# A change to a kernel

A Trainium2 kernel in Tile. Each change is traced through the code before it is run; then its result is given, and at the end why.

## The inputs

From the reference program:

~~~python
D_MODEL = 2048
BATCH = 1
SEQ = 256
DEPTH = 1
MIX_WIDTH = D_MODEL
ATTN_WIDTH = MIX_WIDTH // 2
POOL_WIDTH = MIX_WIDTH - ATTN_WIDTH
N_DIFF_HEADS = 8
DIFF_HEAD_DIM = ATTN_WIDTH // N_DIFF_HEADS // 2
DIFF_V_DIM = 2 * DIFF_HEAD_DIM
POOL_WINDOWS = (2, 4, 8, 16)
N_POOL_GROUPS = len(POOL_WINDOWS)
POOL_GROUP_DIM = POOL_WIDTH // N_POOL_GROUPS
IN_WIDTH = 3 * ATTN_WIDTH + POOL_WIDTH
N_EXPERT_GROUPS = 4
EXPERTS_PER_GROUP = 8
N_EXPERTS = N_EXPERT_GROUPS * EXPERTS_PER_GROUP
TOP_K_FINE = 2
D_FF_EXPERT = D_MODEL // 4
Q_BLOCK = 128
RMS_EPS = 1e-6
NEG_INF = -1e30
kernel_name = "hymba_diffattn_pool_hmoe_block"
_drawn_inputs = setup_inputs
def setup_inputs(seed: int = 0) -> dict:
    key = jax.random.key(seed)
    ks = jax.random.split(key, 20)
    f32 = jnp.float32
    L, D = DEPTH, D_MODEL
    def nrm(k, shape, scale):
        return jax.random.normal(k, shape, f32) * scale
    return {
        "x": jax.random.normal(ks[0], (BATCH, SEQ, D), f32),
        "norm1_g": 1.0 + nrm(ks[1], (L, D), 0.02),
        "w_in": nrm(ks[2], (L, D, IN_WIDTH), D ** -0.5),
        "lambda_q1": nrm(ks[3], (L, DIFF_HEAD_DIM), 0.1),
        "lambda_k1": nrm(ks[4], (L, DIFF_HEAD_DIM), 0.1),
        "lambda_q2": nrm(ks[5], (L, DIFF_HEAD_DIM), 0.1),
        "lambda_k2": nrm(ks[6], (L, DIFF_HEAD_DIM), 0.1),
        "subln_g": 1.0 + nrm(ks[7], (L, DIFF_V_DIM), 0.02),
        "pool_w": nrm(ks[8], (L, N_POOL_GROUPS, POOL_GROUP_DIM, POOL_GROUP_DIM), POOL_GROUP_DIM ** -0.5),
        "pool_scale": 1.0 + nrm(ks[9], (L, POOL_WIDTH), 0.1),
        "w_out": nrm(ks[10], (L, MIX_WIDTH, D), MIX_WIDTH ** -0.5),
        "norm2_g": 1.0 + nrm(ks[11], (L, D), 0.02),
        "w_coarse": nrm(ks[12], (L, D, N_EXPERT_GROUPS), D ** -0.5),
        "b_coarse": nrm(ks[13], (L, N_EXPERT_GROUPS), 0.01),
        "w_fine": nrm(ks[14], (L, N_EXPERT_GROUPS, D, EXPERTS_PER_GROUP), D ** -0.5),
        "b_fine": nrm(ks[15], (L, N_EXPERT_GROUPS, EXPERTS_PER_GROUP), 0.01),
        "w_gate": nrm(ks[16], (L, N_EXPERTS, D, D_FF_EXPERT), D ** -0.5),
        "w_up": nrm(ks[17], (L, N_EXPERTS, D, D_FF_EXPERT), D ** -0.5),
        "w_down": nrm(ks[18], (L, N_EXPERTS, D_FF_EXPERT, D), D_FF_EXPERT ** -0.5),
        "final_norm_g": 1.0 + nrm(ks[19], (D,), 0.02),
    }
def setup_inputs(seed=0):
    import zlib
    import numpy as np
    out = dict(_drawn_inputs(seed))
    spreads = {}
    factors = {'lambda_q2': 54.732,
     'subln_g': 3.14,
     'b_coarse': 30.129,
     'b_fine': 13.991,
     'final_norm_g': 8.466,
     'norm2_g': 3.24}
    for name, (base, spread) in spreads.items():
        noise = np.random.default_rng([zlib.crc32(name.encode()), seed]).standard_normal(out[name].shape)
        drawn = base * np.exp(spread * noise) if base else spread * noise
        out[name] = __import__('jax').numpy.asarray(drawn.astype(out[name].dtype))
    for name, factor in factors.items():
        out[name] = (out[name] * factor).astype(out[name].dtype)
    return out
~~~

## The kernel

This version passes the check below. Parts that the changes do not touch are left out, as marked.

~~~python
import math
from contextlib import ExitStack
import concourse.bass as bass
import concourse.tile as tile
from concourse import mybir
from concourse.masks import make_identity
from concourse._compat import with_exitstack
F32 = mybir.dt.float32
F32R = mybir.dt.float32r
BF16 = mybir.dt.bfloat16
I32 = mybir.dt.int32
AF = mybir.ActivationFunctionType
OP = mybir.AluOpType
AX = mybir.AxisListType
P = 128
T = 2
S = 256
D = 2048
KT = D // P
NCK = 512
NH = 8
HD = 64
VD = 128
NG = 4
EG = 8
NE = NG * EG
FF = 512
NR = NG + NE
C = 32
EB = P // C
EPS = 1e-6
GU_ORDER = ([(h, m) for h in range(2) for m in range(2)], [(h, m) for m in range(2) for h in range(2)])
WINDOWS = (2, 4, 8, 16)
LAM_INIT = 0.8 - 0.6 * math.exp(-0.3 * 0)
N1, N2, N3 = 4, 3, 1
UN = 4096
AHEAD = 3
@with_exitstack
def hybrid_block(ctx: ExitStack, tc: tile.TileContext, x, xT, par, lam4d, rbias, w_in, pool_w, w_out, w_out_b,
                 w_gate, w_up, w_down, out):
    nc = tc.nc
    SB = lambda name, side, bufs=1: tc.tile_pool(name=name, bufs=bufs, side=side, reuse_waits="tile")
    const = ctx.enter_context(SB("const", "left"))
    wpool = ctx.enter_context(SB("wpool", "left"))
    mpool = ctx.enter_context(SB("mpool", "left"))
# ... lines 46 to 48 left out
    def PS(name):
        return psum.enter_context(tc.tile_pool(name=name, bufs=4, space=bass.MemoryType.PSUM, reuse_waits="tile"))
# ... lines 51 to 53 left out
    def bank(name):
        return psB.tile([P, 512], F32, tag="b", name=name)
    def wunit(name):
        return wpool.tile([P, UN], F32, tag="w", name=name, bufs=N1)
    pv = const.tile([P, 4 * KT + KT * NR + 9], F32, name="par")
# ... lines 59 to 63 left out
    xv = x[0].rearrange("(t p) d -> t p d", p=P)
# ... lines 65 to 81 left out
    for j in range(4):
        xr = front.tile([P, 4, S], F32, tag="t4", name=f"xraw{j}", bufs=4)
# ... lines 84 to 102 left out
    lam4 = front.tile([P, 4, HD], F32, name="lam4")
    nc.sync.dma_start(lam4, lam4d[None].to_broadcast([P, 4, HD]))
    rb = const.tile([P, NR], F32, name="rb")
    nc.sync.dma_start(rb, rbias.to_broadcast([P, NR]))
    ones_b = const.tile([P, P], BF16, name="ones_b")
    nc.vector.memset(ones_b, 1.0)
    zero_b = front.tile([P, NCK], BF16, tag="k1", name="zero_b")
    nc.vector.memset(zero_b, 0.0)
    def keep_warm(rhs, n, name):
        pw_ = bank(name)
        for _ in range(n):
            nc.tensor.matmul(pw_[:, 0:rhs.shape[-1]], ones_b, rhs, start=True, stop=True)
    keep_warm(zero_b, 10, "warm0")
    nc.scalar.activation(const.tile([P, 1], F32, tag="root", name="exp0", bufs=2), ones_b[:, 0:1], AF.Exp)
    ident = const.tile([P, P], F32, name="ident")
    make_identity(nc, ident)
    ip = front.tile([P, 3 * P], I32, name="ip")
    negd = front.tile([P, 3 * P], F32, name="negd")
# ... lines 121 to 126 left out
    ones = const.tile([P, P], F32, name="ones")
    nc.vector.memset(ones, 1.0)
    tri_b = const.tile([P, P], BF16, name="tri_b")
    nc.vector.tensor_scalar(tri_b, ip[:, 0:P], 0.0, None, op0=OP.is_ge)
    iota_s = const.tile([P, EB, C], F32, name="iota_s")
    nc.gpsimd.iota(iota_s, pattern=[[0, EB], [1, C]], base=1, channel_multiplier=0,
                   allow_small_or_imprecise_dtypes=True)
    low = const.tile([P, EG, EG], F32, name="low")
# ... lines 135 to 137 left out
    iota_m = const.tile([P, NG], F32, name="iota_m")
    nc.gpsimd.iota(iota_m, pattern=[[1, NG]], base=-NG, channel_multiplier=0,
                   allow_small_or_imprecise_dtypes=True)
    sel = const.tile([P, C], F32, name="sel")
# ... lines 142 to 144 left out
    def rsqrt(pool, dst, ssq, n, tag):
        shp = list(ssq.shape)
        a = pool.tile(shp, F32, tag=tag + "a", name=tag + "a")
        nc.vector.tensor_scalar(a, ssq, 1.0 / n, EPS, op0=OP.mult, op1=OP.add)
        h = pool.tile(shp, I32, tag=tag + "h", name=tag + "h")
        nc.vector.tensor_scalar(h, a.bitcast(I32), 1, None, op0=OP.logical_shift_right)
        nc.vector.tensor_scalar(dst.bitcast(I32), h, -1.0, float(0x5F3759DF), op0=OP.mult, op1=OP.add)
        q = pool.tile(shp, F32, tag=tag + "q", name=tag + "q")
        for _ in range(3):
            nc.vector.tensor_mul(q, dst, dst)
            nc.vector.scalar_tensor_tensor(q, q, -0.5, a, op0=OP.mult, op1=OP.mult)
            nc.vector.scalar_tensor_tensor(dst, q, 1.5, dst, op0=OP.add, op1=OP.mult)
    def rsqrt_of(dst, a, tag):
        q = const.tile(list(a.shape), F32, tag=tag + "q", name=tag + "q", bufs=2)
        nc.scalar.activation(q, a, AF.Sqrt)
        nc.vector.reciprocal(dst, q)
        nc.vector.tensor_mul(q, dst, dst)
        nc.vector.scalar_tensor_tensor(q, q, -0.5, a, op0=OP.mult, op1=OP.mult)
        nc.vector.scalar_tensor_tensor(dst, q, 1.5, dst, op0=OP.add, op1=OP.mult)
    def load_root(after):
        nc.scalar.activation(const.tile([P, 1], F32, tag="root", name="root", bufs=2), after, AF.Sqrt, scale=0.0)
    xhi = [front.tile([P, 8, S], F32R, name=f"xhi{i}") for i in range(2)]
    xlo = [front.tile([P, 8, S], F32R, name=f"xlo{i}") for i in range(2)]
    def split_x(k):
        hi, xk = xhi[k // 8][:, k % 8, :], xraw[k // 4][:, k % 4, :]
        nc.scalar.activation(hi, xk, AF.Copy, scale=g1[:, k:k + 1])
        nc.vector.scalar_tensor_tensor(xlo[k // 8][:, k % 8, :], xk, g1[:, k:k + 1], hi.bitcast(F32),
                                       op0=OP.mult, op1=OP.subtract)
    mhi = [mpool.tile([P, 8, S], F32R, tag="m", name=f"mhi{i}", bufs=4) for i in range(2)]
    mlo = [mpool.tile([P, 8, S], F32R, tag="m", name=f"mlo{i}", bufs=4) for i in range(2)]
    accs = {}
# ... lines 176 to 178 left out
    def split(s_):
        c, jj, i = steps[s_]
        if c not in chunks:
            chunks[c] = load_chunk(c)
        u = chunks[c][jj]
        k = u.shape[1] // 4
        hi, lo = (stage.tile([P, NCK], F32R, tag=n, name=f"{n}{s_}", bufs=AHEAD + 1)
                  .rearrange("p (k n) -> p k n", k=k) for n in ("whi", "wlo"))
        w = u[:, i * k:i * k + k, :]
        nc.scalar.copy(hi, w)
        nc.vector.tensor_sub(lo, w, hi.bitcast(F32))
        parts[s_] = hi, lo
    def multiply(s_):
        c, jj, i = steps[s_]
        whi, wlo = parts.pop(s_)
        ks, n = whi.shape[1:]
        first, last = s_ == start[c], s_ == start[c + 1] - 1
        if first:
            accs[c] = [psA.tile([P, NCK], F32, tag="acc", name=f"acc{c}_{t}")[:, 0:n] for t in range(2)]
        for kk in range(ks):
            k = (4 * orders[c][jj] + i) * ks + kk
            st, sp = first and kk == 0, last and kk == ks - 1
            ahi, alo = ((v[k // 8][:, k % 8, :] for v in (xhi, xlo)) if c < 8 else
                        (v[k // 8][:, k % 8, :] for v in (mhi, mlo)))
            if c < 2 or c >= 8:
                for t in range(T):
                    tp = slice(t * P, (t + 1) * P)
                    nc.tensor.matmul(accs[c][t], ahi[:, tp], whi[:, kk, :], start=st, stop=False)
                    nc.tensor.matmul(accs[c][t], ahi[:, tp], wlo[:, kk, :], start=False, stop=False)
                    nc.tensor.matmul(accs[c][t], alo[:, tp], whi[:, kk, :], start=False, stop=sp)
            else:
                for ct in range(4):
                    o = accs[c][ct // 2][:, ct % 2 * S:ct % 2 * S + S]
                    wh, wl = whi[:, kk, ct * P:(ct + 1) * P], wlo[:, kk, ct * P:(ct + 1) * P]
                    for l, r, b, e in ((wh, ahi, st and ct % 2 == 0, False), (wh, alo, False, False),
                                       (wl, ahi, False, sp)):
                        nc.tensor.matmul(o, l, r, start=b, stop=e, skip_group_check=True)
    along = [[] for _ in range(len(steps) + 1)]
    def at(step):
        def add(f):
            along[step].append(f)
            return f
        return add
    ssq1 = const.tile([P, T], F32, name="ssq1")
    ssq1p = const.tile([P, T, 4], F32, name="ssq1p")
    rstd1 = const.tile([P, T], F32, name="rstd1")
    rrow = front.tile([P, S], F32, name="rrow")
    rrow2 = rrow[:, None, :].to_broadcast([P, 2, S])
    nlam = const.tile([P, 1], F32, name="nlam")
    inv = front.tile([P, 16], F32, name="inv")
    def x_squares(t):
        for n in range(4):
            cs = slice(n * NCK, (n + 1) * NCK)
            nc.scalar.activation(xt[t][:, cs], xt[t][:, cs], AF.Square, accum_out=ssq1p[:, t, n:n + 1])
# ... lines 233 to 235 left out
    def _():
        nc.vector.tensor_reduce(ssq1, ssq1p, axis=AX.X, op=OP.add)
        rsqrt(const, rstd1, ssq1, D, "n1")
        dg = front.tile([P, T, P], F32, tag="k1", name="dg")
        for t in range(T):
            nc.vector.tensor_scalar(dg[:, t, :], ident, rstd1[:, t:t + 1], None, op0=OP.mult)
        evac_v(0)
        @at(32)
        def _():
            prr = bank("prr")
            nc.tensor.matmul(prr[:, 0:S], ones, dg.rearrange("p t s -> p (t s)"), start=True, stop=True)
            nc.vector.tensor_copy(rrow, prr[:, 0:S])
    vt = front.tile([P, T, 8 * VD], F32, name="vt")
    def evac_v(c):
        for t in range(T):
            nc.vector.tensor_scalar(vt[:, t, c * NCK:(c + 1) * NCK], accs[c][t], rstd1[:, t:t + 1], None,
                                    op0=OP.mult)
    at(32)(lambda: evac_v(1))
    @at(36)
    def _():
        lj, ls = lam4[:, 0::2, :], const.tile([P, 2], F32, name="ls")
        nc.vector.tensor_mul(lj, lj, lam4[:, 1::2, :])
        nc.vector.tensor_reduce(ls, lj, axis=AX.X, op=OP.add)
        nc.scalar.activation(ls, ls, AF.Exp)
        nc.vector.tensor_sub(nlam, ls[:, 1:2], ls[:, 0:1])
        nc.vector.tensor_scalar(nlam, nlam, LAM_INIT, None, op0=OP.subtract)
        nc.vector.tensor_scalar(sg, sg, 1.0 - LAM_INIT, None, op0=OP.mult)
        nc.vector.tensor_tensor(wr, wr, g2c[:, :, None].to_broadcast([P, KT, NR]), op=OP.mult)
        nc.gpsimd.iota(inv, pattern=[[1, 16]], base=1, channel_multiplier=0, allow_small_or_imprecise_dtypes=True)
        nc.vector.reciprocal(inv, inv)
    rng = (slice(0, P), slice(P, 3 * P))
    qk, heads, sums = {}, {}, {}
    def evac_qk(c, i):
        d = qk[c, i] = front.tile([P, 4, S], F32, tag="t4", name=f"{'qk'[i]}{c}", bufs=4)
        for j in range(2):
            a = accs[2 + 2 * c + i][j].rearrange("p (c s) -> p c s", c=2)
            if i == 0:
                nc.vector.scalar_tensor_tensor(d[:, 2 * j:2 * j + 2, :], a, HD ** -0.5, rrow2,
                                               op0=OP.mult, op1=OP.mult)
            else:
                nc.vector.tensor_tensor(d[:, 2 * j:2 * j + 2, :], a, rrow2, op=OP.mult)
    def scores(h):
        c = h // 4
        if h % 4 == 0:
            heads[c] = front.tile([P, 4, T, VD], F32, tag="t4", name=f"o{c}", bufs=4)
            sums[c] = front.tile([P, 4, T], F32, tag="ss", name=f"ss{c}", bufs=2)
        q, k = (qk[c, i][:, h % 4, :] for i in range(2))
        s = front.tile([P, 2, 3 * P], F32, tag="s", name=f"s{h}", bufs=2)
# ... lines 284 to 291 left out
        nm = front.tile([P, 2, 2], F32, tag="nm", name=f"nm{h}", bufs=2)
        sm = front.tile([P, 2, 2], F32, tag="sm", name=f"sm{h}", bufs=2)
# ... lines 294 to 306 left out
    def turn(h):
        s = qk.pop(("s", h))
        pa = bank(f"pa{h}")
        for i in range(3):
            nc.tensor.transpose(pa[:, i * P:(i + 1) * P], s[:, 0, i * P:(i + 1) * P], ident)
        aT = qk["a", h] = front.tile([P, 3 * P], F32, tag="aT", name=f"aT{h}", bufs=2)
        nc.scalar.copy(aT, pa[:, 0:3 * P])
    def values(h):
        aT, o, ss = qk.pop(("a", h)), heads[h // 4][:, h % 4], sums[h // 4][:, h % 4, :]
        po = bank(f"po{h}").rearrange("p (t n) -> p t n", t=4)
        hc = slice(h * VD, (h + 1) * VD)
        nc.tensor.matmul(po[:, 0, :], aT[:, 0:P], vt[:, 0, hc], start=True, stop=True)
        nc.tensor.matmul(po[:, 1, :], aT[:, P:2 * P], vt[:, 0, hc], start=True, stop=False)
        nc.tensor.matmul(po[:, 1, :], aT[:, 2 * P:3 * P], vt[:, 1, hc], start=False, stop=True)
        nc.vector.tensor_copy(o, po[:, 0:T, :])
        sq = front.tile([P, VD], F32, tag="sq", name=f"sq{h}", bufs=2)
        for t in range(T):
            nc.scalar.activation(sq, o[:, t, :], AF.Square, accum_out=ss[:, t:t + 1])
    def put_mixed(k, ps, scale):
        hi = mhi[k // 8][:, k % 8, :]
        nc.scalar.activation(hi, ps, AF.Copy, scale=scale)
        nc.vector.scalar_tensor_tensor(mlo[k // 8][:, k % 8, :], ps, scale, hi.bitcast(F32),
                                       op0=OP.mult, op1=OP.subtract)
    def sub_norm(c):
        rs = front.tile([P, 4, T], F32, tag="rs", name=f"rs{c}", bufs=2)
        rsqrt(front, rs, sums[c], VD, "sub")
        nc.vector.tensor_tensor(heads[c], heads[c], rs[:, :, :, None].to_broadcast([P, 4, T, VD]), op=OP.mult)
    def heads_out(c):
        for i in range(4):
            pm = bank(f"pm{c}{i}")
            for t in range(T):
                nc.tensor.transpose(pm[:, t * P:(t + 1) * P], heads[c][:, i, t, :], ident)
            put_mixed(4 * c + i, pm[:, 0:S], sg)
# ... lines 340 to 351 left out
    def windows(gi):
        w, acc = WINDOWS[gi], accs[6 + gi // 2][gi % 2]
        ug = front.tile([P, 2, 16 + S], F32, tag="ug", name=f"ug{gi}", bufs=2)
        nc.vector.memset(ug[:, :, 0:16], 0.0)
        nc.vector.tensor_tensor(ug[:, :, 16:], acc.rearrange("p (c s) -> p c s", c=2), rrow2, op=OP.mult)
        cur, n = ug, 1
        while n < w:
            lo = 16 - (w - 2 * n)
            nxt = front.tile([P, 2, 16 + S], F32, tag="win", name=f"win{gi}_{n}", bufs=2)
            nc.vector.tensor_add(nxt[:, :, lo:], cur[:, :, lo:], cur[:, :, lo - n:16 + S - n])
            cur, n = nxt, 2 * n
        pd = pools[gi] = front.tile([P, 2, S], F32, tag="pd", name=f"pd{gi}", bufs=2)
        nc.vector.scalar_tensor_tensor(pd[:, :, w:], cur[:, :, 16 + w:], 1.0 / w, ug[:, :, 16 + w:],
                                       op0=OP.mult, op1=OP.subtract)
        nc.vector.tensor_mul(pd[:, :, 0:w], cur[:, :, 16:16 + w], inv[:, None, 0:w].to_broadcast([P, 2, w]))
        nc.vector.tensor_sub(pd[:, :, 0:w], pd[:, :, 0:w], ug[:, :, 16:16 + w])
    def pool_out(gi):
        pd = pools.pop(gi)
        pp = bank(f"pp{gi}").rearrange("p (e s) -> p e s", e=2)
        for et in range(2):
            for ct in range(2):
                nc.tensor.matmul(pp[:, et, :], pw[:, gi, ct, et * P:(et + 1) * P], pd[:, ct, :],
                                 start=(ct == 0), stop=(ct == 1))
        for et in range(2):
            put_mixed(NH + 2 * gi + et, pp[:, et, :], psc[:, 2 * gi + et:2 * gi + et + 1])
    @at(start[6])
    def _():
        nonlocal pw
        pw = wunit("pw")[:, 0:2048].rearrange("p (g c e) -> p g c e", g=4, c=2)
        nc.sync.dma_start(pw, pool_w)
    pw = None
    for gi in range(4):
        at(start[7 + gi // 2] + 2 * (gi % 2))(lambda gi=gi: windows(gi))
        at(start[7 + gi // 2] + 6 + 2 * (gi % 2))(lambda gi=gi: pool_out(gi))
    ht, lgp = [], []
    back = None
    cols = [(n * NCK, NCK) for n in range(3)] + [(3 * NCK + n * NCK // 2, NCK // 2) for n in range(2)]
    ssq2 = const.tile([P, T, 5], F32, name="ssq2")
    def residual(n):
        c0, cn = cols[n]
        cs = slice(c0, c0 + cn)
        if n == 0:
            for t in range(T):
                lgp.append(bank(f"lgp{t}"))
        for t in range(T):
            nc.vector.tensor_add(ht[t][:, cs], ht[t][:, cs], accs[8 + n][t])
            sq = back.tile([P, NCK], F32, tag="eo" + "hl"[t], name=f"sq2{n}{t}", bufs=1)
            if t and n == 4:
                nc.vector.scalar_tensor_tensor(sq[:, 0:cn], ht[t][:, cs], 1.0, ht[t][:, cs], op0=OP.mult,
                                               op1=OP.mult, accum_out=ssq2[:, t, n:n + 1])
            else:
                nc.scalar.activation(sq[:, 0:cn], ht[t][:, cs], AF.Square, accum_out=ssq2[:, t, n:n + 1])
    ss2 = const.tile([P, T], F32, name="ss2")
    @at(start[12] + 4)
    def _():
        nc.vector.tensor_reduce(ss2, ssq2[:, :, 0:4], axis=AX.X, op=OP.add)
        nc.vector.tensor_scalar(ss2, ss2, 1.0 / D, EPS, op0=OP.mult, op1=OP.add)
        load_root(ss2[:, 0:1])
    hTs = {}
    def turn_h(n):
        c0, cn = cols[n]
        for t in range(T):
            pt = bank(f"hTp{n}{t}")
            for kk in range(cn // P):
                nc.tensor.transpose(pt[:, kk * P:(kk + 1) * P], ht[t][:, c0 + kk * P:c0 + (kk + 1) * P], ident)
            hT = hTs[n, t] = back.tile([P, 4, P], F32, tag=f"part{t}", name=f"hT{n}{t}", bufs=1)
            (nc.scalar.copy if t else nc.vector.tensor_copy)(hT[:, 0:cn // P, :].rearrange("p k s -> p (k s)"),
                                                             pt[:, 0:cn])
    def logits(n):
        c0, cn = cols[n]
        for t in range(T):
            hT = hTs.pop((n, t))
            for kk in range(cn // P):
                k = c0 // P + kk
                nc.tensor.matmul(lgp[t][:, 0:NR], hT[:, kk, :], wr[:, k, :], start=(k == 0), stop=(k == KT - 1))
    for n in range(4):
        at(start[9 + n])(lambda n=n: residual(n))
        at(start[9 + n] + 2)(lambda n=n: turn_h(n))
        at(start[9 + n] + 4)(lambda n=n: logits(n))
    for s_ in range(AHEAD):
        split_x(s_)
        split(s_)
    for s_ in range(len(steps)):
        if s_ + AHEAD < KT:
            split_x(s_ + AHEAD)
        if s_ + AHEAD < len(steps):
            split(s_ + AHEAD)
        if s_ == start[8] + 12:
            right.close()
            back = right.enter_context(SB("back", "right"))
            for t in range(T):
                ht.append(back.tile([P, D], F32, name=f"h{t}"))
                nc.sync.dma_start(ht[t], xv[t])
        for f in along[s_]:
            f()
        multiply(s_)
    residual(4)
    turn_h(4)
    logits(4)
    nc.vector.scalar_tensor_tensor(ss2, ssq2[:, :, 4], 1.0 / D, ss2, op0=OP.mult, op1=OP.add)
    rstd2 = const.tile([P, T], F32, name="rstd2")
    rsqrt_of(rstd2, ss2, "n2")
    hot = back.tile([P, NCK // 2], BF16, tag="hot", name="hot", bufs=1)
    nc.scalar.copy(hot, ht[0][:, D - NCK // 2:])
    keep_warm(hot, 44, "warm1")
    lg = const.tile([P, T, NR], F32, name="lg")
    for t in range(T):
        nc.vector.scalar_tensor_tensor(lg[:, t, :], lgp[t][:, 0:NR], rstd2[:, t:t + 1], rb,
                                       op0=OP.mult, op1=OP.add)
    left.close()
    psum.close()
    stage2 = left.enter_context(SB("stage2", "left"))
    psA, psB = PS("psA2"), PS("psB2")
    def small(name, *shape):
        return const.tile([P, *shape], F32, name=name)
    coarse = lg[:, :, 0:NG]
    fine = lg[:, :, NG:].rearrange("p t (g e) -> p t g e", g=NG)
    ohg, cm, cat = small("ohg", T, NG), small("cm", T), small("cat", T)
    nc.vector.tensor_reduce(cm, coarse, axis=AX.X, op=OP.max)
    for t in range(T):
        nc.vector.scalar_tensor_tensor(ohg[:, t, :], coarse[:, t, :], cm[:, t:t + 1], iota_m,
                                       op0=OP.is_equal, op1=OP.mult)
    nc.vector.tensor_reduce(cat, ohg, axis=AX.X, op=OP.min)
    nc.vector.tensor_tensor(ohg, iota_m[:, None, :].to_broadcast([P, T, NG]),
                            cat[:, :, None].to_broadcast([P, T, NG]), op=OP.is_equal)
    fp, fs = small("fp", T, NG, EG), small("fs", T, EG)
    nc.vector.tensor_mul(fp, fine, ohg[:, :, :, None].to_broadcast([P, T, NG, EG]))
    nc.vector.tensor_reduce(fs, fp.rearrange("p t g e -> p t e g"), axis=AX.X, op=OP.add)
    gt, eq = small("gt", T, EG, EG), small("eq", T, EG, EG)
    rank, sel8 = small("rank", T, EG), small("sel8", T, EG)
    other = fs[:, :, None, :].to_broadcast([P, T, EG, EG])
    own = fs[:, :, :, None].to_broadcast([P, T, EG, EG])
    nc.vector.tensor_tensor(eq, other, own, op=OP.is_equal)
    nc.vector.tensor_tensor(gt, other, own, op=OP.is_gt)
# ... lines 486 to 488 left out
    msk = const.tile([P, T, NG, EG], BF16, name="msk")
    ohg_b = ohg[:, :, :, None].to_broadcast([P, T, NG, EG])
    nc.vector.tensor_scalar(sel8, rank, 2.0, None, op0=OP.is_lt)
    nc.vector.tensor_tensor(msk, ohg_b, sel8[:, :, None, :].to_broadcast([P, T, NG, EG]), op=OP.mult)
    mskf = msk.rearrange("p t g e -> p t (g e)")
    pos = bank("pos")
    nc.tensor.matmul(pos[:, 0:NE], tri_b, mskf[:, 0, :], start=True, stop=True)
    nc.tensor.matmul(pos[:, NE:2 * NE], ones_b, mskf[:, 0, :], start=True, stop=False)
    nc.tensor.matmul(pos[:, NE:2 * NE], tri_b, mskf[:, 1, :], start=False, stop=True)
    slot = small("slot", T, NE)
    nc.vector.tensor_tensor(slot, pos[:, 0:2 * NE].rearrange("p (t e) -> p t e", t=T), mskf, op=OP.mult)
    gate_v = w_gate[0].rearrange("e (p k) f -> e p k f", k=KT)
    up_v = w_up[0].rearrange("e (p k) f -> e p k f", k=KT)
    down_v = w_down[0].rearrange("e (p k) n -> e p k n", k=4)
    ring = ["b"] * N2 + ["w"] * N1 + ["s"] * N3
    nth = [0]
    def unit(name):
        r = ring[nth[0] % len(ring)]
        nth[0] += 1
        pool, bufs = {"b": (back, N2), "w": (wpool, N1), "s": (stage2, N3)}[r]
        return pool.tile([P, UN], F32, tag=r, name=name, bufs=bufs)
    def load_expert(e):
        gu, ds = ([], []), []
        for h, m in GU_ORDER[e == NE - 1]:
            u = unit(f"w{'gu'[m]}{e}_{h}").rearrange("p (k f) -> p k f", k=8)
            src = (gate_v, up_v)[m][e, :, 8 * h:8 * h + 8, :]
            n = 4 if e == NE - 1 else 8
            for k in range(0, 8, n):
                nc.sync.dma_start(u[:, k:k + n, :], src[:, k:k + n, :])
            gu[m].extend([u[:, 0:4, :], u[:, 4:8, :]])
        if e == 0:
            for f in range(4):
                pool, tag, bufs = (back, "b1", 1) if f == 0 else (mpool, "m", 4)
                ds.append(pool.tile([P, D], F32, tag=tag, name=f"wd{e}_{f}", bufs=bufs))
                nc.sync.dma_start(ds[-1], down_v[e, :, f, :])
        elif e < NE - 1:
            for h in range(2):
                u = unit(f"wd{e}_{h}").rearrange("p (f n) -> p f n", f=2)
                nc.sync.dma_start(u, down_v[e, :, 2 * h:2 * h + 2, :])
                ds.extend([u[:, 0, :], u[:, 1, :]])
        else:
            for h in range(2):
                u = unit(f"wd{e}_{h}").rearrange("p (j f n) -> p j f n", j=2, f=4)
                for j in range(2):
                    ds.append(u[:, j])
                    w = NCK if 2 * h + j < 3 else NCK // 2
                    for c0 in range(0, NCK, w):
                        n0 = (2 * h + j) * NCK + c0
                        nc.sync.dma_start(ds[-1][:, :, c0:c0 + w], down_v[e, :, :, n0:n0 + w])
        return gu, ds
    def gather(b):
        oh = back.tile([P, T, EB, C], F32, tag="oh", name=f"oh{b}", bufs=1)
        ohr = back.tile([P, T, EB, C], F32, tag="ohr", name=f"ohr{b}", bufs=1)
        nc.vector.tensor_tensor(oh, slot[:, :, b * EB:(b + 1) * EB, None].to_broadcast([P, T, EB, C]),
                                iota_s[:, None].to_broadcast([P, T, EB, C]), op=OP.is_equal)
        for t in range(T):
            last_ohr = nc.vector.tensor_scalar(ohr[:, t], oh[:, t], rstd2[:, t:t + 1], None, op0=OP.mult)
        xe = mpool.tile([P, KT, P], F32, tag="m", name=f"xe{b}", bufs=4)
        def step(k4):
            pg_ = bank(f"pg{b}_{k4}")
            for kk in range(4):
                for t in range(T):
                    nc.tensor.matmul(pg_[:, kk * P:(kk + 1) * P], ht[t][:, 4 * k4 + kk::KT],
                                     ohr[:, t].rearrange("p e s -> p (e s)"), start=(t == 0), stop=(t == T - 1))
            nc.vector.tensor_tensor(xe[:, 4 * k4:4 * k4 + 4, :], pg_.rearrange("p (k s) -> p k s", k=4),
                                    g2[:, 4 * k4:4 * k4 + 4, None].to_broadcast([P, 4, P]), op=OP.mult)
        return xe, step, last_ohr
    def expert_in(e, xe, gu, step=None):
        i = e % EB
        acc = [psA.tile([P, 512], F32, tag="acc", name=f"gu{e}{m}") for m in range(2)]
        for h, m in GU_ORDER[e == NE - 1]:
            for j in (2 * h, 2 * h + 1):
                if step and m == 0:
                    step(j)
                for kk in range(4):
                    nc.tensor.matmul(acc[m][C * kk:C * (kk + 1), :], xe[:, 4 * j + kk, i * C:(i + 1) * C],
                                     gu[m][j][:, kk, :], start=(j == 0), stop=(j == 3))
        hT = bank(f"hT{e}").rearrange("p (m f s) -> p m f s", m=4, f=4)
        for m in range(2):
            part = back.tile([P, FF], F32, tag=f"part{m}", name=f"part{m}_{e}", bufs=1)
            (nc.scalar.copy if m == 0 else nc.vector.tensor_copy)(
                part.rearrange("s (k p) -> s k p", k=4), acc[m].rearrange("s (p k) -> s k p", k=4))
            for f in range(4):
                nc.tensor.matmul(hT[:, m, f, :], part[:, f * P:(f + 1) * P], sel, start=True, stop=True)
        hs = back.tile([P, 4, C], F32, tag="hs", name=f"hs{e}", bufs=2)
        nc.scalar.activation(hs, hT[:, 0], AF.Silu)
        nc.vector.tensor_mul(hs, hs, hT[:, 1])
        return hs
    def way_back(e):
        pb = bank(f"pb{e}")
        rep = back.tile([P, T, P], F32, tag="rep", name=f"rep{e}", bufs=1)
        for t in range(T):
            nc.vector.tensor_scalar(rep[:, t], iota_s.rearrange("p a s -> p (a s)"), slot[:, t, e:e + 1],
                                    None, op0=OP.is_equal)
            nc.tensor.transpose(pb[:, t * P:(t + 1) * P], rep[:, t], ident)
        for t in range(T):
            nc.tensor.matmul(pb[:, S:S + 1], rep[:, t], cwf[:, t, e:e + 1], start=(t == 0), stop=(t == T - 1))
        bk = back.tile([P, T, P], F32R, tag="bk", name=f"bk{e}", bufs=2)
        nc.vector.tensor_copy(bk, pb[:, 0:S].rearrange("p (t s) -> p t s", t=T))
        ws_ = back.tile([P, 1], F32, tag="ws", name=f"ws{e}", bufs=2)
        nc.vector.tensor_copy(ws_, pb[:, S:S + 1])
        return bk, ws_
    def weighted(pd, ws_, n, name, last=False):
        if last:
            t = wpool.tile([P, 4, NCK], F32R, tag="w", name=f"eo{name}", bufs=N1)
            hi, lo = t[:, 0, 0:n], t[:, 1, 0:n]
        else:
            hi, lo = (back.tile([P, NCK], F32R, tag="eo" + v, name=f"eo{v}{name}", bufs=1) for v in "hl")
        nc.scalar.activation(hi, pd[:, 0:n], AF.Copy, scale=ws_)
        nc.vector.scalar_tensor_tensor(lo, pd[:, 0:n], ws_, hi.bitcast(F32), op0=OP.mult, op1=OP.subtract)
        return hi, lo
    def expert_out(e, hs, ds, bk, ws_):
        pd = bank(f"pd{e}")
        for f in range(4):
            for n in range(4):
                nc.tensor.matmul(pd[C * n:C * (n + 1), :], hs[:, f, :], ds[f][:, n * NCK:(n + 1) * NCK],
                                 start=(f == 0), stop=(f == 3))
        eo = weighted(pd, ws_, NCK, e)
        for t in range(T):
            for n in range(4):
                ps = bank(f"py{e}_{t}{n}")
                rows = slice(C * n, C * (n + 1))
                for i in range(2):
                    nc.tensor.matmul(ps, bk[rows, t, :], eo[i][rows, :], start=(i == 0), stop=(i == 1))
                cs = slice(n * NCK, (n + 1) * NCK)
                nc.vector.tensor_add(y[t][:, cs], (ht if e == 0 else y)[t][:, cs], ps)
    def square_sum(t, n):
        c0, cn = cols[n]
        ys = y[t][:, c0:c0 + cn]
        sq = back.tile([P, NCK], F32, tag=f"part{t}", name=f"sq3{n}{t}", bufs=1)
        if n == 4 and t:
            nc.vector.scalar_tensor_tensor(sq[:, 0:cn], ys, 1.0, ys, op0=OP.mult, op1=OP.mult,
                                           accum_out=ssq3[:, t, n:n + 1])
        else:
            nc.scalar.activation(sq[:, 0:cn], ys, AF.Square, accum_out=ssq3[:, t, n:n + 1])
    def down(e, hs, ds, ws_, n):
        c0, cn = cols[n]
        pd = bank(f"pd{e}{n}")
        for f in range(4):
            nc.tensor.matmul(pd[C * f:C * (f + 1), 0:cn], hs[:, f, :], ds[c0 // NCK][:, f, c0 % NCK:c0 % NCK + cn],
                             start=True, stop=True)
        return weighted(pd, ws_, cn, f"{e}_{n}", True)
    def add_up(e, bk, eo, n, t):
        c0, cn = cols[n]
        ps = bank(f"py{e}_{t}{n}")
        for i in range(2):
            nc.tensor.matmul(ps[:, 0:cn], bk[:, t, :], eo[i], start=(i == 0), stop=(i == 1))
        nc.vector.tensor_add(y[t][:, c0:c0 + cn], y[t][:, c0:c0 + cn], ps[:, 0:cn])
        square_sum(t, n)
    def final_rstd():
        nc.vector.tensor_reduce(ss3, ssq3, axis=AX.X, op=OP.add)
        nc.vector.tensor_scalar(ss3, ss3, 1.0 / D, EPS, op0=OP.mult, op1=OP.add)
        rsqrt_of(rstd3, ss3, "n3")
    def overflow(hnT):
        kcnt = const.tile([P, 1], F32, name="kcnt")
        cwo = const.tile([P, T, NE], F32, name="cwo")
        iota_e = const.tile([P, NE], F32, name="iota_e")
        pick = const.tile([P, NE], F32, name="pick")
        ccol = const.tile([P, 1], F32, name="ccol")
        nc.gpsimd.iota(iota_e, pattern=[[1, NE]], base=0, channel_multiplier=0,
                       allow_small_or_imprecise_dtypes=True)
        nc.vector.tensor_scalar(cwo, slot, float(C), None, op0=OP.is_gt)
        nc.vector.tensor_mul(cwo, cwo, cwf)
        for t in range(T):
            dgr = back.tile([P, T, P], F32, tag="rep", name=f"dgr{t}", bufs=1)[:, 0]
            nc.vector.tensor_scalar(dgr, ident, rstd2[:, t:t + 1], None, op0=OP.mult)
            for k4 in range(4):
                pt = bank(f"hnp{t}{k4}")
                for kk in range(4):
                    nc.tensor.matmul(pt[:, kk * P:(kk + 1) * P], ht[t][:, 4 * k4 + kk::KT], dgr,
                                     start=True, stop=True)
                nc.vector.tensor_tensor(hnT[:, 4 * k4:4 * k4 + 4, :], pt.rearrange("p (k s) -> p k s", k=4),
                                        g2[:, 4 * k4:4 * k4 + 4, None].to_broadcast([P, 4, P]), op=OP.mult)
            nc.vector.memset(kcnt, 0.0)
            with tc.For_i(0, NE, 1) as e:
                acc = [psA.tile([P, 512], F32, tag="acc", name=f"og{t}{m}") for m in range(2)]
                for m, v in enumerate((gate_v, up_v)):
                    for k in range(KT):
                        wt = back.tile([P, FF], F32, tag=f"part{m}", name=f"ow{t}{m}{k}", bufs=1)
                        nc.sync.dma_start(wt, v[bass.ds(e, 1), :, k, :].rearrange("o p f -> (o p) f"))
                        for f in range(4):
                            nc.tensor.matmul(acc[m][:, f * P:(f + 1) * P], wt[:, f::4], hnT[:, k, :],
                                             start=(k == 0 and f == 0), stop=(k == KT - 1), skip_group_check=True)
                hs = back.tile([P, FF], F32, tag="eoh", name=f"ohs{t}", bufs=1)
                nc.scalar.activation(hs, acc[0], AF.Silu)
                nc.vector.tensor_mul(hs, hs, acc[1])
                nc.vector.tensor_scalar(pick, iota_e, kcnt, None, op0=OP.is_equal)
                nc.vector.tensor_mul(pick, pick, cwo[:, t, :])
                nc.vector.tensor_reduce(ccol, pick, axis=AX.X, op=OP.add)
                nc.vector.tensor_scalar(kcnt, kcnt, 1.0, None, op0=OP.add)
                for n in range(4):
                    cs = slice(n * NCK, (n + 1) * NCK)
                    po = bank(f"opo{t}{n}")
                    for f in range(4):
                        wt = back.tile([P, FF], F32, tag=f"part{f % 2}", name=f"owd{t}{n}{f}", bufs=1)
                        nc.sync.dma_start(wt, down_v[bass.ds(e, 1), :, f, cs].rearrange("o p f -> (o p) f"))
                        nc.tensor.matmul(po, hs[:, f * P:(f + 1) * P], wt, start=(f == 0), stop=(f == 3))
                    nc.vector.scalar_tensor_tensor(y[t][:, cs], po, ccol, y[t][:, cs], op0=OP.mult, op1=OP.add)
            for n in range(5):
                square_sum(t, n)
        final_rstd()
    ws = {0: load_expert(0)}
    xe, step, routed = gather(0)
    keep_warm(hot, 18, "warm2")
    ws[1] = load_expert(1)
    y = [mpool.tile([P, D], F32, tag="m", name=f"y{t}", bufs=4) for t in range(T)]
    hs0 = expert_in(0, xe, ws[0][0], step)
    def weigh():
        ce, pg, w12 = small("ce", T, NG), small("pg", T), small("w12", T, EG)
        m1, wsum = small("m1", T), small("wsum", T)
        nc.vector.tensor_tensor(ce, coarse, cm[:, :, None].to_broadcast([P, T, NG]), op=OP.subtract)
        nc.scalar.activation(ce, ce, AF.Exp)
        nc.vector.tensor_reduce(pg, ce, axis=AX.X, op=OP.add)
        nc.vector.tensor_reduce(m1, fs, axis=AX.X, op=OP.max)
        nc.vector.tensor_tensor(w12, fs, m1[:, :, None].to_broadcast([P, T, EG]), op=OP.subtract)
        nc.scalar.activation(w12, w12, AF.Exp)
        nc.vector.tensor_mul(w12, w12, sel8)
        nc.vector.tensor_reduce(wsum, w12, axis=AX.X, op=OP.add)
        nc.vector.tensor_mul(wsum, wsum, pg)
        nc.vector.reciprocal(wsum, wsum)
        nc.vector.tensor_tensor(w12, w12, wsum[:, :, None].to_broadcast([P, T, EG]), op=OP.mult)
        cw = small("cw", T, NG, EG)
        nc.vector.tensor_tensor(cw, ohg_b, w12[:, :, None, :].to_broadcast([P, T, NG, EG]), op=OP.mult)
        pcn = bank("pcn")
        for t in range(T):
            nc.tensor.matmul(pcn[:, 0:NE], ones_b, mskf[:, t, :], start=(t == 0), stop=(t == T - 1))
        most = small("most", 1)
        most_i = const.tile([P, 1], I32, name="most_i")
        nc.vector.tensor_reduce(most, pcn[:, 0:NE], axis=AX.X, op=OP.max)
        nc.vector.tensor_copy(most_i, most)
        return cw.rearrange("p t g e -> p t (g e)"), most_i
    with tc.issue_after(routed.ins):
        cwf, most_i = weigh()
        bk0 = way_back(0)
    ssq3 = const.tile([P, T, 5], F32, name="ssq3")
    for e in range(NE):
        if 1 < e + 1 < NE:
            ws[e + 1] = ws.get(e + 1) or load_expert(e + 1)
        if e and e % EB == 0:
            xe, step, _ = gather(e // EB)
            for j in range(4):
                step(j)
        gu, ds = ws.pop(e)
        hs = expert_in(e, xe, gu) if e else hs0
        bk, ws_ = way_back(e) if e else bk0
        if e < NE - 1:
            expert_out(e, hs, ds, bk, ws_)
        if e == NE - 4:
            gf = mpool.tile([P, D], F32, tag="m", name="gf", bufs=4)
            for n in range(4):
                dgf = back.tile([P, 4, P], F32, tag="part1", name=f"dgf{n}", bufs=1)
                for kk in range(4):
                    nc.vector.tensor_scalar(dgf[:, kk, :], ident, gfc[:, 4 * n + kk:4 * n + kk + 1], None, op0=OP.mult)
                pgf = bank(f"pgf{n}")
                nc.tensor.matmul(pgf, ones, dgf.rearrange("p k s -> p (k s)"), start=True, stop=True)
                nc.scalar.copy(gf[:, n * NCK:(n + 1) * NCK], pgf)
    load_root(hs[:, 0, 0:1])
    ss3 = const.tile([P, T], F32, name="ss3")
    rstd3 = const.tile([P, T], F32, name="rstd3")
    keep_warm(ones_b, 40, "warm3")
    eo = down(e, hs, ds, ws_, 0)
    for n in range(5):
        nxt = down(e, hs, ds, ws_, n + 1) if n < 4 else None
        for t in range(T):
            add_up(e, bk, eo, n, t)
        eo = nxt
    final_rstd()
    n_most = nc.values_load(most_i[0:1, 0:1], min_val=0, max_val=S)
    hnT = mpool.tile([P, KT, P], F32, tag="m", name="hnT", bufs=4)
# ... lines 758 to 761 left out
        for c0, c1 in ((0, 256), (256, 768), (768, 1280), (1280, 2048)):
# ... lines 763 to 765 left out
_OUTS = [((1, 256, 2048), 'float32')]
# ... lines 767 to 770 left out
    tiles = lambda v: v.reshape(-1, P).T
# ... lines 772 to 789 left out
def kernel(**inputs):
# ... lines 791 to 797 left out
    for name, a in _layout(inputs).items():
        a = _np.ascontiguousarray(a)
        arrays[f"in_{name}_dram"] = a
        args.append(nc.dram_tensor(f"in_{name}_dram", a.shape, _mybir.dt.from_np(a.dtype), kind="ExternalInput").ap())
    for i, (shape, dtype) in enumerate(_OUTS):
        dt = _mybir.dt.from_np(_np.dtype(dtype))
        args.append(nc.dram_tensor(f"out_{i}_dram", shape, dt, kind="ExternalOutput").ap())
# ... lines 805 to 810 left out
~~~

## The check

Each version is built for the chip and then run in the instruction-level simulator with its race detector on. The run must end, and the outputs must be finite and agree with the reference within bounds. A version can fail by a data race, a semaphore race, a deadlock, NaN or inf, wrong values, a read of memory that it has not written, or a refusal by the build. The simulator fills memory that was never written with NaN and refuses most reads of bytes that still belong to an earlier tile. Tile gives a tile its slot at its first write; tiles of one tag take their slots in the order in which the code first writes them, while other ready work may be reordered; a deadlock over slots is found when the kernel is built.

## Change 1, to the kernel above

~~~diff
--- before.py
+++ after.py
@@ -383,24 +383,33 @@
     for gi in range(4):
         at(start[7 + gi // 2] + 2 * (gi % 2))(lambda gi=gi: windows(gi))
         at(start[7 + gi // 2] + 6 + 2 * (gi % 2))(lambda gi=gi: pool_out(gi))
-    ht, lgp = [], []
+    ht, lgp, xb = [], [], {}
     back = None
     cols = [(n * NCK, NCK) for n in range(3)] + [(3 * NCK + n * NCK // 2, NCK // 2) for n in range(2)]
     ssq2 = const.tile([P, T, 5], F32, name="ssq2")
+    def load_x(n):
+        c0, cn = cols[n]
+        for t in range(T):
+            xb[n, t] = back.tile([P, NCK], F32, tag="eo" + "hl"[t], name=f"xb{n}{t}", bufs=1)[:, 0:cn]
+            nc.gpsimd.dma_start(xb[n, t], xv[t][:, c0:c0 + cn])
+    def by_rows(t, n):
+        c0, cn = cols[n]
+        return ht[t].rearrange("s k p -> s p k")[:, c0 // KT:(c0 + cn) // KT, :]
+    def keep_h(n):
+        for t in range(T):
+            nc.scalar.copy(by_rows(t, n), xb[n, t].rearrange("s (p k) -> s p k", k=KT))
     def residual(n):
-        c0, cn = cols[n]
-        cs = slice(c0, c0 + cn)
         if n == 0:
             for t in range(T):
                 lgp.append(bank(f"lgp{t}"))
         for t in range(T):
-            nc.vector.tensor_add(ht[t][:, cs], ht[t][:, cs], accs[8 + n][t])
-            sq = back.tile([P, NCK], F32, tag="eo" + "hl"[t], name=f"sq2{n}{t}", bufs=1)
+            h, acc = xb[n, t], accs[8 + n][t]
+            nc.vector.tensor_add(h, h, acc)
             if t and n == 4:
-                nc.vector.scalar_tensor_tensor(sq[:, 0:cn], ht[t][:, cs], 1.0, ht[t][:, cs], op0=OP.mult,
-                                               op1=OP.mult, accum_out=ssq2[:, t, n:n + 1])
+                nc.vector.scalar_tensor_tensor(acc, h, 1.0, h, op0=OP.mult, op1=OP.mult,
+                                               accum_out=ssq2[:, t, n:n + 1])
             else:
-                nc.scalar.activation(sq[:, 0:cn], ht[t][:, cs], AF.Square, accum_out=ssq2[:, t, n:n + 1])
+                nc.scalar.activation(acc, h, AF.Square, accum_out=ssq2[:, t, n:n + 1])
     ss2 = const.tile([P, T], F32, name="ss2")
     @at(start[12] + 4)
     def _():
@@ -413,7 +422,7 @@
         for t in range(T):
             pt = bank(f"hTp{n}{t}")
             for kk in range(cn // P):
-                nc.tensor.transpose(pt[:, kk * P:(kk + 1) * P], ht[t][:, c0 + kk * P:c0 + (kk + 1) * P], ident)
+                nc.tensor.transpose(pt[:, kk * P:(kk + 1) * P], xb[n, t][:, kk * P:(kk + 1) * P], ident)
             hT = hTs[n, t] = back.tile([P, 4, P], F32, tag=f"part{t}", name=f"hT{n}{t}", bufs=1)
             (nc.scalar.copy if t else nc.vector.tensor_copy)(hT[:, 0:cn // P, :].rearrange("p k s -> p (k s)"),
                                                              pt[:, 0:cn])
@@ -427,7 +436,8 @@
     for n in range(4):
         at(start[9 + n])(lambda n=n: residual(n))
         at(start[9 + n] + 2)(lambda n=n: turn_h(n))
-        at(start[9 + n] + 4)(lambda n=n: logits(n))
+        at(start[9 + n] + 3)(lambda n=n: keep_h(n))
+        at(start[9 + n] + 4)(lambda n=n: (logits(n), load_x(n + 1)))
     for s_ in range(AHEAD):
         split_x(s_)
         split(s_)
@@ -440,8 +450,8 @@
             right.close()
             back = right.enter_context(SB("back", "right"))
             for t in range(T):
-                ht.append(back.tile([P, D], F32, name=f"h{t}"))
-                nc.sync.dma_start(ht[t], xv[t])
+                ht.append(back.tile([P, KT, P], F32, name=f"h{t}"))
+            load_x(0)
         for f in along[s_]:
             f()
         multiply(s_)
@@ -452,8 +462,9 @@
     rstd2 = const.tile([P, T], F32, name="rstd2")
     rsqrt_of(rstd2, ss2, "n2")
     hot = back.tile([P, NCK // 2], BF16, tag="hot", name="hot", bufs=1)
-    nc.scalar.copy(hot, ht[0][:, D - NCK // 2:])
+    nc.scalar.copy(hot, xb[4, 0])
     keep_warm(hot, 44, "warm1")
+    keep_h(4)
     lg = const.tile([P, T, NR], F32, name="lg")
     for t in range(T):
         nc.vector.scalar_tensor_tensor(lg[:, t, :], lgp[t][:, 0:NR], rstd2[:, t:t + 1], rb,
@@ -507,22 +518,29 @@
         nth[0] += 1
         pool, bufs = {"b": (back, N2), "w": (wpool, N1), "s": (stage2, N3)}[r]
         return pool.tile([P, UN], F32, tag=r, name=name, bufs=bufs)
+    def single(name, own):
+        return back.tile([P, D], F32, tag="b1", name=name, bufs=1) if own else \
+            mpool.tile([P, D], F32, tag="m", name=name, bufs=4)
     def load_expert(e):
         gu, ds = ([], []), []
         for h, m in GU_ORDER[e == NE - 1]:
+            if (e, h, m) == (0, 0, 0):
+                for k in range(0, 8, 4):
+                    gu[0].append(single(f"wg0_{k}", k == 0).rearrange("p (k f) -> p k f", k=4))
+                    nc.sync.dma_start(gu[0][-1], gate_v[0, :, k:k + 4, :])
+                continue
             u = unit(f"w{'gu'[m]}{e}_{h}").rearrange("p (k f) -> p k f", k=8)
             src = (gate_v, up_v)[m][e, :, 8 * h:8 * h + 8, :]
             n = 4 if e == NE - 1 else 8
             for k in range(0, 8, n):
                 nc.sync.dma_start(u[:, k:k + n, :], src[:, k:k + n, :])
             gu[m].extend([u[:, 0:4, :], u[:, 4:8, :]])
-        if e == 0:
-            for f in range(4):
-                pool, tag, bufs = (back, "b1", 1) if f == 0 else (mpool, "m", 4)
-                ds.append(pool.tile([P, D], F32, tag=tag, name=f"wd{e}_{f}", bufs=bufs))
+        if e < 2:
+            for f in range(2):
+                ds.append(single(f"wd{e}_{f}", e and f == 0))
                 nc.sync.dma_start(ds[-1], down_v[e, :, f, :])
-        elif e < NE - 1:
-            for h in range(2):
+        if e < NE - 1:
+            for h in range(e < 2, 2):
                 u = unit(f"wd{e}_{h}").rearrange("p (f n) -> p f n", f=2)
                 nc.sync.dma_start(u, down_v[e, :, 2 * h:2 * h + 2, :])
                 ds.extend([u[:, 0, :], u[:, 1, :]])
@@ -537,23 +555,21 @@
                         nc.sync.dma_start(ds[-1][:, :, c0:c0 + w], down_v[e, :, :, n0:n0 + w])
         return gu, ds
     def gather(b):
-        oh = back.tile([P, T, EB, C], F32, tag="oh", name=f"oh{b}", bufs=1)
-        ohr = back.tile([P, T, EB, C], F32, tag="ohr", name=f"ohr{b}", bufs=1)
-        nc.vector.tensor_tensor(oh, slot[:, :, b * EB:(b + 1) * EB, None].to_broadcast([P, T, EB, C]),
-                                iota_s[:, None].to_broadcast([P, T, EB, C]), op=OP.is_equal)
-        for t in range(T):
-            last_ohr = nc.vector.tensor_scalar(ohr[:, t], oh[:, t], rstd2[:, t:t + 1], None, op0=OP.mult)
+        oh = back.tile([P, T, EB, C], F32, tag="oh", name=f"oh{b}", bufs=2)
+        last_oh = nc.vector.tensor_tensor(
+            oh, slot[:, :, b * EB:(b + 1) * EB, None].to_broadcast([P, T, EB, C]),
+            iota_s[:, None].to_broadcast([P, T, EB, C]), op=OP.is_equal)
         xe = mpool.tile([P, KT, P], F32, tag="m", name=f"xe{b}", bufs=4)
         def step(k4):
             pg_ = bank(f"pg{b}_{k4}")
             for kk in range(4):
                 for t in range(T):
-                    nc.tensor.matmul(pg_[:, kk * P:(kk + 1) * P], ht[t][:, 4 * k4 + kk::KT],
-                                     ohr[:, t].rearrange("p e s -> p (e s)"), start=(t == 0), stop=(t == T - 1))
+                    nc.tensor.matmul(pg_[:, kk * P:(kk + 1) * P], ht[t][:, 4 * k4 + kk, :],
+                                     oh[:, t].rearrange("p e s -> p (e s)"), start=(t == 0), stop=(t == T - 1))
             nc.vector.tensor_tensor(xe[:, 4 * k4:4 * k4 + 4, :], pg_.rearrange("p (k s) -> p k s", k=4),
                                     g2[:, 4 * k4:4 * k4 + 4, None].to_broadcast([P, 4, P]), op=OP.mult)
-        return xe, step, last_ohr
-    def expert_in(e, xe, gu, step=None):
+        return xe, step, last_oh
+    def expert_in(e, xe, gu, rs, step=None):
         i = e % EB
         acc = [psA.tile([P, 512], F32, tag="acc", name=f"gu{e}{m}") for m in range(2)]
         for h, m in GU_ORDER[e == NE - 1]:
@@ -566,8 +582,11 @@
         hT = bank(f"hT{e}").rearrange("p (m f s) -> p m f s", m=4, f=4)
         for m in range(2):
             part = back.tile([P, FF], F32, tag=f"part{m}", name=f"part{m}_{e}", bufs=1)
-            (nc.scalar.copy if m == 0 else nc.vector.tensor_copy)(
-                part.rearrange("s (k p) -> s k p", k=4), acc[m].rearrange("s (p k) -> s k p", k=4))
+            o, a = part.rearrange("s (k p) -> s k p", k=4), acc[m].rearrange("s (p k) -> s k p", k=4)
+            if m == 0:
+                nc.scalar.activation(o, a, AF.Copy, scale=rs)
+            else:
+                nc.vector.tensor_scalar(o, a, rs, None, op0=OP.mult)
             for f in range(4):
                 nc.tensor.matmul(hT[:, m, f, :], part[:, f * P:(f + 1) * P], sel, start=True, stop=True)
         hs = back.tile([P, 4, C], F32, tag="hs", name=f"hs{e}", bufs=2)
@@ -582,12 +601,12 @@
                                     None, op0=OP.is_equal)
             nc.tensor.transpose(pb[:, t * P:(t + 1) * P], rep[:, t], ident)
         for t in range(T):
-            nc.tensor.matmul(pb[:, S:S + 1], rep[:, t], cwf[:, t, e:e + 1], start=(t == 0), stop=(t == T - 1))
+            nc.tensor.matmul(pb[:, S:S + 2], rep[:, t], cwr[:, t, e:NE + 1:NE - e], start=(t == 0), stop=(t == T - 1))
         bk = back.tile([P, T, P], F32R, tag="bk", name=f"bk{e}", bufs=2)
         nc.vector.tensor_copy(bk, pb[:, 0:S].rearrange("p (t s) -> p t s", t=T))
-        ws_ = back.tile([P, 1], F32, tag="ws", name=f"ws{e}", bufs=2)
-        nc.vector.tensor_copy(ws_, pb[:, S:S + 1])
-        return bk, ws_
+        ws_ = back.tile([P, 2], F32, tag="ws", name=f"ws{e}", bufs=2)
+        nc.vector.tensor_copy(ws_, pb[:, S:S + 2])
+        return bk, ws_[:, 0:1], ws_[:, 1:2]
     def weighted(pd, ws_, n, name, last=False):
         if last:
             t = wpool.tile([P, 4, NCK], F32R, tag="w", name=f"eo{name}", bufs=N1)
@@ -611,7 +630,11 @@
                 for i in range(2):
                     nc.tensor.matmul(ps, bk[rows, t, :], eo[i][rows, :], start=(i == 0), stop=(i == 1))
                 cs = slice(n * NCK, (n + 1) * NCK)
-                nc.vector.tensor_add(y[t][:, cs], (ht if e == 0 else y)[t][:, cs], ps)
+                if e:
+                    nc.vector.tensor_add(y[t][:, cs], y[t][:, cs], ps)
+                else:
+                    v = [a.rearrange("s (p k) -> s p k", k=KT) for a in (y[t][:, cs], ps)]
+                    nc.vector.tensor_add(v[0], ht[t].rearrange("s k p -> s p k")[:, 32 * n:32 * n + 32, :], v[1])
     def square_sum(t, n):
         c0, cn = cols[n]
         ys = y[t][:, c0:c0 + cn]
@@ -655,7 +678,7 @@
             for k4 in range(4):
                 pt = bank(f"hnp{t}{k4}")
                 for kk in range(4):
-                    nc.tensor.matmul(pt[:, kk * P:(kk + 1) * P], ht[t][:, 4 * k4 + kk::KT], dgr,
+                    nc.tensor.matmul(pt[:, kk * P:(kk + 1) * P], ht[t][:, 4 * k4 + kk, :], dgr,
                                      start=True, stop=True)
                 nc.vector.tensor_tensor(hnT[:, 4 * k4:4 * k4 + 4, :], pt.rearrange("p (k s) -> p k s", k=4),
                                         g2[:, 4 * k4:4 * k4 + 4, None].to_broadcast([P, 4, P]), op=OP.mult)
@@ -692,7 +715,6 @@
     keep_warm(hot, 18, "warm2")
     ws[1] = load_expert(1)
     y = [mpool.tile([P, D], F32, tag="m", name=f"y{t}", bufs=4) for t in range(T)]
-    hs0 = expert_in(0, xe, ws[0][0], step)
     def weigh():
         ce, pg, w12 = small("ce", T, NG), small("pg", T), small("w12", T, EG)
         m1, wsum = small("m1", T), small("wsum", T)
@@ -707,8 +729,9 @@
         nc.vector.tensor_mul(wsum, wsum, pg)
         nc.vector.reciprocal(wsum, wsum)
         nc.vector.tensor_tensor(w12, w12, wsum[:, :, None].to_broadcast([P, T, EG]), op=OP.mult)
-        cw = small("cw", T, NG, EG)
-        nc.vector.tensor_tensor(cw, ohg_b, w12[:, :, None, :].to_broadcast([P, T, NG, EG]), op=OP.mult)
+        cw = small("cw", T, NE + 1)
+        nc.vector.tensor_copy(cw[:, :, NE], rstd2)
+        nc.vector.tensor_tensor(cw[:, :, 0:NE].rearrange("p t (g e) -> p t g e", g=NG), ohg_b, w12[:, :, None, :].to_broadcast([P, T, NG, EG]), op=OP.mult)
         pcn = bank("pcn")
         for t in range(T):
             nc.tensor.matmul(pcn[:, 0:NE], ones_b, mskf[:, t, :], start=(t == 0), stop=(t == T - 1))
@@ -716,10 +739,12 @@
         most_i = const.tile([P, 1], I32, name="most_i")
         nc.vector.tensor_reduce(most, pcn[:, 0:NE], axis=AX.X, op=OP.max)
         nc.vector.tensor_copy(most_i, most)
-        return cw.rearrange("p t g e -> p t (g e)"), most_i
+        return cw, most_i
     with tc.issue_after(routed.ins):
-        cwf, most_i = weigh()
+        cwr, most_i = weigh()
+        cwf = cwr[:, :, 0:NE]
         bk0 = way_back(0)
+    hs0 = expert_in(0, xe, ws[0][0], bk0[2], step)
     ssq3 = const.tile([P, T, 5], F32, name="ssq3")
     for e in range(NE):
         if 1 < e + 1 < NE:
@@ -729,8 +754,8 @@
             for j in range(4):
                 step(j)
         gu, ds = ws.pop(e)
-        hs = expert_in(e, xe, gu) if e else hs0
-        bk, ws_ = way_back(e) if e else bk0
+        bk, ws_, rs = way_back(e) if e else bk0
+        hs = expert_in(e, xe, gu, rs) if e else hs0
         if e < NE - 1:
             expert_out(e, hs, ds, bk, ws_)
         if e == NE - 4:
~~~

### Trace

1. The diff, hunk by hunk.
- `load_x`, `by_rows`, `keep_h`, `residual`: x arrives per column block in `xb[n, t]` (tags "eoh"/"eol", bufs=1, GpSimd DMA). The residual is added in `xb`, the squares go into the PSUM tile `accs[8 + n][t]`, and `keep_h` copies into `ht`.
- `turn_h`: the transposes read `xb`.
- Schedule: `keep_h(n)` at +3, `load_x(n + 1)` at +4.
- `ht` becomes `[P, KT, P]` with no DMA; `load_x(0)` is called there.
- `hot` is copied from `xb[4, 0]`; `keep_h(4)` is added.
- `single`, `load_expert`: new use of the tags "b1" (1 slot) and "m" (4 slots); the ring counts change.
- `gather`: `ohr` is removed, "oh" gets bufs=2, `ht` is indexed by k.
- `expert_in`: evacuation is scaled by `rs`.
- `way_back`: a two-column matmul, `ws_` is `[P, 2]`.
- `expert_out`, `overflow`: new `ht` views.
- `weigh`: `cw` gains column 32 = `rstd2`. `expert_in(0)` moves after `way_back(0)`, and the loop swaps the same two calls.

2. Do the `xb` slots turn over? In code order: `load_x(0)`, `residual(0)`, `turn_h(0)`, `keep_h(0)`, then `load_x(1)`. Every reader of `xb[n, t]` comes before the DMA of `xb[n+1, t]`. `xb[4, t]` is loaded at `start[12] + 4` and read by `residual(4)`, `turn_h(4)`, the `hot` copy (256 columns against `NCK // 2` = 256) and `keep_h(4)`. The next "eoh" tile belongs to `weighted`, much later. `steps` and `start` are defined in lines left out. The DMA is F32 to F32. One slot per tag is enough.

3. Is `ht` fully written, and in the layout its readers use? `keep_h` stores `ht[s, k, p] = h[s, 16p + k]`. `by_rows` covers p = 0:32, 32:64, 64:96, 96:112, 112:128 for the five blocks, so all 128 values are written before `gather(0)`. The slice `ht[t][:, 4*k4 + kk, :]` holds columns k, k+16, …, the same set as the old `k::KT`. In `expert_out`, block n = 3 reads p = 96:128, which is columns 1536:2048, matching `cs`. The indices agree.

4. Is the square into `acc` legal? The Trainium skill, "PSUM — Partial Sum Buffer", states that ScalarE and VectorE may write 4-byte dtypes to PSUM; `acc` is F32. Both tensor inputs of the `scalar_tensor_tensor` are `h`, in SBUF. The add reads `acc` before the square overwrites it, and the square depends on the add through `h`. The next tile in that "acc" slot opens with `start=st`, true on its first matmul, and each t has its own bank for c ≥ 8, so the squares are overwritten rather than summed.

5. Does the `rstd2` scale arrive correctly? The slice `e:NE + 1:NE - e` gives columns (0, 32) at e = 0, (16, 32) at e = 16 and (31, 32) at e = 31: two columns each time. `tensor_copy(cw[:, :, NE], rstd2)` writes column 32 before `way_back(0)`. `rep` repeats slots 1..32 four times, so partition 32·kk + s − 1 of `pb[:, S + 1]` holds the `rstd2` of the token in slot s. `acc[m]` has the partial sum for kk at those same partitions. Scaling each partial before the `sel` matmul equals scaling the token, and empty slots give 0·0. The t = 0 matmul has `start=True` and t = 1 adds onto the same two columns; the transposed data in `pb[:, 0:S]` is left in place.

6. Space. "oh" at two slots equals the old "oh" plus "ohr" (2 × 1 KiB). `ht` stays at 8 KiB per tile, `xb` has the size of the old `sq`, and "b1" and "m" tiles stay at 8 KiB. `ws` and `cw` grow by a few bytes.

7. The ring `b,b,b,w,w,w,w,s`. Expert 0 takes indices 0–2 (three gate/up units) and 3 (`range(True, 2)`, h = 1). Expert 1 takes 4–7 and 8. Index 8 is a "b" tile and waits for the release of `wu0_0`, which `expert_in(0)` reads. `ds` gets f = 0, 1 from `single` and f = 2, 3 from the unit, in the right order. On "b1", `wd1_0` (`e and f == 0` true) waits for `wg0_0`, also released in `expert_in(0)`. Both waits therefore rest on `expert_in(0)` being able to run.

8. Can `expert_in(0)` run? It needs `xe0`, tag "m", bufs=4. `gather(0)` only calls `mpool.tile` for it. The first write is `nc.vector.tensor_tensor(xe[:, 4 * k4:4 * k4 + 4, :], ...)` inside `step`, which `expert_in(0, xe, ws[0][0], bk0[2], step)` calls. That line stands after `ws[1] = load_expert(1)`. First writes on "m", in code order after the four `mhi`/`mlo` tiles:
- `wg0_4`: `single(..., k == 0)` with k = 4.
- `wd0_0`: `e and f == 0` is 0 for e = 0.
- `wd0_1`.
- `wd1_1`: e = 1, f = 1.
- `xe0`, the fifth.

Before the change the list was `wd0_1`, `wd0_2`, `wd0_3`, `xe0`: four tiles, with `load_expert(1)` taking none.

9. Which of the four holders can be released before `xe0` is written?
- `wg0_4` is `gu[0][1]`, read by the j = 1 matmuls, whose stationary operand is `xe[:, 4 + kk, ...]`.
- `wd0_0` and `wd0_1` are read in `expert_out(0)` with `hs0`, which `expert_in(0)` builds from `xe0`.
- `wd1_1` is read in `expert_out(1)` with an `hs` built from `xe0` again, since `EB` = 4 experts share it.

None frees without `xe0`. Slots are given at the first write, and tiles of one tag are first written in code order, so `xe0` cannot overtake `wd1_1`.

10. Does the blocked `wd1_0` ahead of it change this? If the DMA of `wd1_1` is reordered past `wd1_0`, it takes the fourth slot and `xe0` has none. If it stays behind `wd1_0`, it waits for `wg0_0`, whose reader is the j = 0 matmul on `xe0`, while `xe0` waits for its turn behind `wd1_1`. Both schedules close a cycle through `xe0`.

11. Remaining places. With "m" set aside, `way_back(e)` before `expert_in(e)` holds one "b" bank, `pb`, which both copies release. "bk" and "ws" have two slots, and their readers for e − 1 precede the write for e + 1. The `tensor_add` at e = 0 takes one PSUM input, `ps`. The removed `ht` DMA and `ohr` scaling carried no wait that another instruction relied on; `issue_after` now hangs on `last_oh`, also a VectorE instruction. `overflow` keeps its own `rstd2` through `dgr`.

12. Weighing. The layout, scaling and PSUM changes close in steps 2–6, and no operand there breaks an engine rule. The fault in steps 8–10 is structural: five "m" tiles compete for four slots, and the fifth is the one every holder waits on. It does not depend on timing or data, and a cycle over slots is found when the kernel is built, before any value is computed. The waits in step 7 hang on the same cycle. The expected result is a deadlock on the tag "m" between `xe0` and `wd1_1`.

Verdict before the run: it deadlocks (chance of passing: 6 in 100).

### Result

The version deadlocked.

~~~text
DeadlockException: Deadlock detected!
Tile wd1_0_3693 (needed by I-3694, InstDMACopy from kernel.py::541) is waiting for a slot of tag 'b1' of pool 'back' (bufs=1); all of that tag's slots are held by wg0_0_3647.
Tile wd1_1_3697 (needed by I-3698, InstDMACopy from kernel.py::545) is waiting for a slot of tag 'b' of pool 'back' (bufs=3); all of that tag's slots are held by wg0_1_3653, wu0_0_3651, wu0_1_3655.
Tile rep2_4023 (needed by I-4024, InstTensorScalarPtr from kernel.py::600) is waiting for a slot of tag 'rep' of pool 'back' (bufs=1); all of that tag's slots are held by rep1_3896.
Tile xe0_3665 (needed by I-3750, InstTensorTensor from kernel.py::569) is waiting for a slot of tag 'm' of pool 'mpool' (bufs=4); all of that tag's slots are held by wd0_0_3657, wd0_1_3659, wd1_1_3695, wg0_4_3649.
Tile oh3_5378 (needed by I-5379, InstTensorTensor from kernel.py::559) is waiting for a slot of tag 'oh' of pool 'back' (bufs=2); all of that tag's slots are held by oh1_4276, oh2_4827.
Tile wg2_1_3887 (needed by I-3888, InstDMACopy from kernel.py::536) is waiting for a slot of tag 'w' of pool 'wpool' (bufs=4); all of that tag's slots are held by wd0_1_3661, wg1_0_3685, wg1_1_3689, wu1_0_3687.
Tile wg3_0_4010 (needed by I-4011, InstDMACopy from kernel.py::536) is waiting for a slot of tag 's' of pool 'stage2' (bufs=1); all of that tag's slots are held by wu1_1_3691.
If the tiles on a line above must be live at the same time, raise bufs= for their tag or give some of them another tag.
  line 830, in kernel: with _tile.TileContext(nc) as tc:
~~~

## Trying a fix

Steps 8 to 10 found it: `xe0` waits on tag 'm' (bufs=4) behind `wg0_4`, `wd0_0`, `wd0_1` and `wd1_1`. Writing expert 1's weights after `expert_in(0)` puts `wd1_1` fifth, where it waits only for `wg0_4`; the placement by `single` stays.

~~~diff
--- before.py
+++ after.py
@@ -714,5 +714,4 @@
     xe, step, routed = gather(0)
     keep_warm(hot, 18, "warm2")
-    ws[1] = load_expert(1)
     y = [mpool.tile([P, D], F32, tag="m", name=f"y{t}", bufs=4) for t in range(T)]
     def weigh():
@@ -746,4 +745,5 @@
         bk0 = way_back(0)
     hs0 = expert_in(0, xe, ws[0][0], bk0[2], step)
+    ws[1] = load_expert(1)
     ssq3 = const.tile([P, T, 5], F32, name="ssq3")
     for e in range(NE):
~~~

The order on 'm' becomes `wg0_4`, `wd0_0`, `wd0_1`, `xe0`, `wd1_1`, `y0`, `y1`. The fifth waits for `wg0_4`, the last two for `wd0_0` and `wd0_1`, all read without them. `xe1` later takes the slot of `wd1_1`. The ring order and all sizes stay, and `ws[1]` still exists before e = 1. The remaining risk is a value fault or race that the build error hid; steps 2 to 6 make it small. Chance of passing: 88 in 100.

The patched version passed the check.

The run passed: the build found no cycle over slots, and the simulator saw no race or wrong value. The patch cures the fault for the check; the patched version was not run on a chip. The `wd1_1` load on "m" now starts only after the j = 1 gate matmuls of `expert_in(0)` have read `wg0_4`, and the other loads of expert 1 now stand later in code order. No run tested the other hunks alone.

## Why change 1 failed

The rule that decides the case is Tile's: a tile gets its slot at its first write, not at its `tile()` call, and tiles of one tag are first written in code order. The first write of `xe` is in `step`, so declaring it in `gather(0)` reserved nothing.

`load_expert(1)` also preceded `expert_in(0, ...)` in the passing kernel. There it used only ring units, so `xe0` was the fourth "m" tile and had a slot.

On a chip. The build stops while the instructions are being ordered, so no program exists and nothing reaches a chip.

The trace in hindsight. Steps 8 and 9 decided it, and they hold. The message settles step 10: its first branch occurred, since `wd1_1_3695` holds an "m" slot while `wd1_0_3693` still waits on "b1". It also confirms both waits of step 7; the "b" tile at ring index 8 is `wd1_1_3697`. The trace named no second fault, and the run of the patched version showed none. That version keeps the code of steps 2 to 6, so those passed together, in the simulator only. Step 2 rested on `steps` and `start`, which are left out, and step 4 on the pool behind `psA`, also left out.

To carry over. When a change moves prefetch loads onto a tag shared with a compute tile, list that tag's first writes in code order, counting a tile where it is first written and not at its `tile()` call. If `bufs` earlier tiles hold the slots and each has a use that cannot run until the later tile is written, the build deadlocks.
